# A change to a kernel

A Trainium2 kernel in raw Bass. Each change is traced through the code before it is run; then its result is given, and at the end why.

## The inputs

From the reference program:

~~~python
D_MODEL = 1024
BATCH = 1
SEQ = 512
DEPTH = 1
EPS = 1e-6
N_MOD = 6
CONV_WIDTH = D_MODEL
CONV_KERNEL = 31
MLSTM_HEADS = 4
MLSTM_HEAD_DIM = D_MODEL // MLSTM_HEADS
MLSTM_WIDTH = MLSTM_HEADS * MLSTM_HEAD_DIM
QK_CONV = 4
CHUNK = 64
D_FF = ((8 * D_MODEL + 3 * 256 - 1) // (3 * 256)) * 256
N_GLU = 2 * CONV_WIDTH
N_QK = 2 * MLSTM_WIDTH
N_V = MLSTM_WIDTH
N_O = MLSTM_WIDTH
N_IF = 2 * MLSTM_HEADS
N_MERGE = 2 * D_MODEL
N_IN = N_GLU + N_QK + N_V + N_O + N_IF + N_MERGE
IN_SPLITS = (N_GLU, N_GLU + N_QK, N_GLU + N_QK + N_V, N_GLU + N_QK + N_V + N_O,
             N_GLU + N_QK + N_V + N_O + N_IF)
F_BIAS_OFFSET = N_GLU + N_QK + N_V + N_O + MLSTM_HEADS
DEPTH_2 = 2
N_MIXERS = 3
BLOCK = 128
ROPE_THETA = 500000.0
ROPE_FRAC = 4
NEG_INF = -1e30
A_HEADS = 8
A_QK_DIM = 128
A_ROPE_DIM = A_QK_DIM // ROPE_FRAC
A_NOPE_DIM = A_QK_DIM - A_ROPE_DIM
A_V_DIM = 128
A_KV_RANK = 256
IDX_HEADS = 16
IDX_DIM = 64
TOPK_MAX = 256
B_HEADS = 16
B_KV_HEADS = 4
B_WINDOW = 128
def setup_inputs(seed=0):
    out = dict(first_inputs(seed))
    for name, value in second_inputs(seed + 1).items():
        if name != "x":
            out[name + "_2"] = value
    return out
def setup_inputs(seed=0):
    import zlib
    import numpy as np
    out = dict(_drawn_inputs(seed))
    spreads = {}
    factors = {'conv_dw_b': 5.385,
     'conv_ln_b': 8.0,
     'b_conv_pw': 5.262,
     'qk_conv_b': 8.0,
     'mlstm_norm_g': 3.018,
     'g_mem_2': 8.0,
     'g_final_2': 8.7,
     'a_kv_norm_2': 8.0,
     'b_sinks_2': 30.759,
     'f_conv_b_2': 17.639,
     'g_ffn_2': 8.0}
    for name, (base, spread) in spreads.items():
        noise = np.random.default_rng([zlib.crc32(name.encode()), seed]).standard_normal(out[name].shape)
        drawn = base * np.exp(spread * noise) if base else spread * noise
        out[name] = __import__('jax').numpy.asarray(drawn.astype(out[name].dtype))
    for name, factor in factors.items():
        out[name] = (out[name] * factor).astype(out[name].dtype)
    return out
~~~

## The kernel

This version passes the check below. Parts that the changes do not touch are left out, as marked.

~~~python
from contextlib import ExitStack
import concourse.bass as bass
import concourse.mybir as mybir
import numpy as np
F32 = mybir.dt.float32
F32R = mybir.dt.float32r
I32 = mybir.dt.int32
ACT = mybir.ActivationFunctionType
ALU = mybir.AluOpType
AX = mybir.AxisListType.X
P = 128
T = 512
TB = T // P
D = 1024
DT = D // P
HEADS = 4
KW = 31
QW = 4
FF = 2816
FT = FF // P
# ... lines 21 to 23 left out
IDX_HEADS = 16
TOPK = 128
B_HEADS = 16
EPS = 1e-6
NEG = -1e30
OUTSIDE = -3.0e38
# ... lines 30 to 35 stand in the diff
STAGES = [
    ("glu", 8), ("qk", 8), ("gates", 1), ("v", 4), ("o", 4),
    ("merge_mlstm", 4), ("merge_conv", 4), ("conv_pw", 4), ("mix_out", 4),
    ("a_mem", 2), *ffn_stages(0), ("a_idx", 4), ("a_keys", 1), ("a_kv", 1), ("a_qmem", 1), ("a_q", 4), ("a_uk", 1), ("a_uv", 1),
    ("a_out", 8), *ffn_stages(1),
    ("b_mem", 2), ("b_q", 4), ("b_k", 1), ("b_v", 1), ("b_qmem", 1), ("b_out", 8), *ffn_stages(2),
]
NO_SLOT = {"a_mem", "b_mem"}
PIECES = {"a_mem": 0, "b_mem": 0, "a_keys": 4, "a_uk": 2, "gates": 2, **{f"ffn{k}_up{half}": 2 for k in range(3) for half in range(2)}}
SPLIT = {"a_out", "b_out", "glu", "qk", "a_q", "a_idx", "a_keys", "a_kv", "a_qmem", "b_q", "b_k", "b_v", "b_qmem", "gates", "v", "o", "merge_mlstm", "merge_conv", "conv_pw", "mix_out"} | {name for k in range(3) for name, _ in ffn_stages(k)}
def job_table():
    first, loaded, split, before, n, count = {}, {}, [], [], 0, [0, 0]
    for name, jobs in STAGES:
        first[name] = n
        for j in range(jobs):
            count[n % 2] += 16 * PIECES.get(name, 1)
            loaded[n] = count[n % 2]
            before.append(sum(split[n % 2::2]))
            split.append(name in SPLIT)
            n += 1
    return first, loaded, split, before
# ... lines 57 to 68 left out
COLUMNS = [("b_ada", 48), ("c", 8), ("norm_mix_g", 8), ("b_glu", 16), ("b_qk", 16), ("b_o", 8), ("b_merge", 16),
           ("dw_w", DT * KW), ("dw_b", 8), ("ln_g", 8), ("ln_b", 8), ("b_pw", 8), ("qk_w", 16 * QW), ("qk_b", 16),
           ("mlstm_g", 8), ("norm_ffn_g", 8), ("final_g", 8), ("g_mix", 16), ("g_ffn", 16), ("g_mem", 8),
           ("g_last", 8), ("kv_g", 2), ("fconv_w", 2 * FT * 3), ("fconv_b", 2 * FT), ("sinks", B_HEADS),
           ("b_if", 1)]
COL, NCOL = {}, 0
# ... lines 75 to 86 left out
def constants():
# ... lines 88 to 90 left out
    for name, half, heads in (("rot32", 16, 1), ("rot64", 8, 2)):
# ... lines 92 to 115 left out
    for name, rot, period in (("inv32", 32, P), ("inv64", 16, 64)):
        inv = np.float32(500000.0) ** (-np.arange(0, rot, 2, dtype=np.float32) / np.float32(rot))
        col = np.zeros((P, 1), np.float32)
# ... lines 119 to 151 left out
def build(nc, io):
    ctx = ExitStack()
    with ctx:
# ... lines 155 to 159 left out
        xT = sb("xT", [P, DT, T])
# ... lines 161 to 166 left out
        rstd = sb("rstd", [P, T])
        square = sb("square", [P, 2, T])
# ... lines 169 to 230 left out
        hid = [split_region("hid_hi", HALVES[0][1], T)]
# ... lines 232 to 235 left out
        RING = 4
# ... lines 237 to 264 left out
        banks = [ctx.enter_context(nc.psum_tensor(f"bank{i}", [P, T], F32)) for i in range(8)]
# ... lines 266 to 274 left out
        S = {n: sem(n) for n in (
            "start_ready mix_square0 mix_square1 rows_inverse rows_spread half_upper half_lower rows_ready "
            "mem_square mem_ready x_in ada_rows_done ada_rows_copied ada_first_done ada_begun ada_summed ada_copied ada_cols_done "
            "gates_zero gate_cum gate_ready cols_in cons_in consts_in pos_in vbias_in vbias_sums mem_in out_written pads_zero silu_c_ready modg_ready angle_ready "
            "square_ready square_used root_ready norm_ready norm_scaled norm_hi hid_hi_ready hid_ready sig_ready qk_raw conv4_begun conv4_ready conv_begun conv_taken "
            "softplus_ready g_turned decay_ready g_cols_ready nm_ready em_ready "
# ... lines 281 to 287 left out
        def col(name, i):
            return cols[:, COL[name] + i:COL[name] + i + 1]
# ... lines 290 to 295 left out
        def con(name, n=P, p=P):
            return cons[0:p, CON[name]:CON[name] + n]
# ... lines 298 to 300 left out
        SIZE = {name: (OUT_K * P if name in ("a_out", "b_out") else DT * 2 * P) for name in SPLIT}
# ... lines 302 to 327 left out
        TILES_BEFORE, NORM_NO = {}, {}
# ... lines 329 to 349 left out
        def norm_root(act, name):
            tiles, w = NORM_TILES[name]
            act.wait_ge(S["square_used"], TILES_BEFORE[name] + tiles)
            if TILES_BEFORE[name]:
                act.wait_ge(S["norm_ready"], TILES_BEFORE[name])
            out = root(name)[:, 0:w]
            nc.scalar.activation(out, banks[4][:, 0:w], ACT.Sqrt, bias=con("eps", 1)).then_inc(S["root_ready"], 1)
# ... lines 357 to 370 left out
        def late_upper(act, norm, name, j):
            n = LATE_TILES[norm] + j
            act.wait_ge(S["resid_ready"], n + 1)
            nc.scalar.activation(h_split[0][:, j, :], banks[2 * one(name, j)[0]][:], ACT.Identity,
                                 scale=late_gain(norm, j)).then_inc(S["late_hi"], 1)
# ... lines 376 to 393 left out
        def late_dve(dve, steps, norm, name, gate=None):
# ... lines 395 to 443 left out
            mean = con("mean_d") if tiles == DT else con("mean_r")
# ... lines 445 to 450 left out
                                 stop=(c == tiles - 1)).then_inc(S["square_used"], 1)
        def norm_dve(dve, steps, name, src, dst, gain, shift=None):
            tiles, w = NORM_TILES[name]
            dve.wait_ge(S["root_ready"], NORM_NO[name] + 1)
            inv = root(name)[:, 0:w]
            steps.did(nc.vector.reciprocal(inv, inv))
            steps.settle()
            for c in range(tiles):
                ins = nc.vector.scalar_tensor_tensor(out=dst[:, c, 0:w], in0=src[:, c, 0:w], scalar=gain(c),
                                                     in1=inv, op0=ALU.mult, op1=ALU.mult)
                if shift is not None:
                    steps.did(ins)
                    steps.settle()
                    ins = nc.vector.tensor_scalar(dst[:, c, 0:w], dst[:, c, 0:w], shift(c), None, ALU.add)
                ins.then_inc(S["norm_ready"], 1)
# ... lines 466 to 469 left out
        def norm_dve_split(dve, steps, name, src, gain, shift=None):
# ... lines 471 to 479 left out
            def lower(c):
# ... lines 481 to 489 left out
                ins.then_inc(S["norm_ready"], 1)
# ... lines 491 to 495 left out
        def a_groups():
            for hd in range(A_HEADS):
                for b in range(TB):
                    n = (b + 1) * P
                    mask = con("causal_bias") if b == 0 else chosen_at(b)
                    yield dict(b=b, n=n, scores=[(n, tile(hd)[:, b * P:(b + 1) * P], k_heads[:, hd, 0:n])], mask=mask,
                               scale=P ** -0.5, heads=[(0, n)], out=[part[:, hd, :] for part in out_split["a_out"]],
# ... lines 503 to 534 left out
        def _(sp):
            w_in = io["w_in"].rearrange("(c p) n -> p c n", p=P)
            sp.dma_start(cols[:], io["columns"]).then_inc(S["cols_in"], 16)
            sp.dma_start(cons[:, 0:EARLY_CONSTS], io["constants"][:, 0:EARLY_CONSTS]).then_inc(S["cons_in"], 16)
            def fetch(name, kc, width, pieces, i, u, p):
                for lo, hi, src in pieces:
                    sp.dma_start(slot(p, kc, width)[:, :, lo:hi], src[:, :, 2 * i + u, :]).then_inc(weights_in[p], 16)
            def load(name, kc, width, pieces, also=None):
# ... lines 543 to 551 left out
                for i, u, p, use in pairs(sp, name, first):
                    if split:
                        sp.wait_ge(lo_ready[p], SPLITS_BEFORE[n0 + u] + i)
                    else:
                        sp.wait_ge(product_done[p], use)
# ... lines 557 to 559 left out
            def slot_free(n):
                p = n % 2
                before = slot_before(n)
                if JOB_SPLIT[before]:
                    sp.wait_ge(lo_ready[p], SPLITS_BEFORE[n])
                else:
                    sp.wait_ge(product_done[p], before // 2 + 1)
            def cut(w, lo, hi, n):
                return w[:, :, lo:hi].rearrange("p c (j n) -> p c j n", n=n)
            def load_one(name, j, kc, width, pieces):
                p, use = one(name, j)
                slot_free(FIRST[name] + j)
                for lo, hi, src in pieces:
                    sp.dma_start(slot(p, kc, width)[:, :, lo:hi], src).then_inc(weights_in[p], 16)
# ... lines 574 to 580 left out
            def load_glu(j):
# ... lines 582 to 584 left out
                sp.dma_start(slot(p, 1, DT * 2 * P)[:, 0, :], io["w_glu"][j]).then_inc(weights_in[p], 16)
            for half in range(2):
                sp.dma_start(xT[:, 4 * half:4 * half + 4, :].rearrange("p a b -> p (a b)"),
                             io["x"][:, 4 * T * half:4 * T * (half + 1)]).then_inc(x_first_in[half], 16)
            load_glu(0)
            for c in range(DT):
                sp.dma_start(ada_first[c], io["w_ada_first"][c]).then_inc(ada_first_in[c], 16)
            load_glu(1)
            sp.dma_start(cons[:, EARLY_CONSTS:], io["constants"][:, EARLY_CONSTS:]).then_inc(S["consts_in"], 16)
# ... lines 594 to 596 left out
            sp.wait_ge(S["gates_zero"], 1)
# ... lines 598 to 603 left out
            sp.wait_ge(S["num_ready"], HEADS)
            sp.wait_ge(S["den_ready"], HEADS)
            sp.dma_start(memT, io["mem"].rearrange("(c p) t -> p c t", p=P)).then_inc(S["mem_in"], 16)
            sp.wait_ge(S["num_ready"], HEADS)
            sp.dma_start(pos_int, io["positions"]).then_inc(S["pos_in"], 16)
            load("conv_pw", DT, 2 * P, [(0, 2 * P, cut(io["w_conv_pw"][0].rearrange("(c p) n -> p c n", p=P), 0, D, 2 * P))])
            load("mix_out", DT, 2 * P, [(0, 2 * P, cut(io["w_out"][0].rearrange("(c p) n -> p c n", p=P), 0, D, 2 * P))])
            def load_mem(k):
                if k:
                    sp.wait_ge(S["hid_ready"], 2 + FT * (k + 1))
                else:
                    sp.wait_ge(S["gated"], DT)
                sp.dma_start(mem_weights[k], io["w_mem_kv_2"][k].rearrange("(c p) n -> p c n", p=P)).then_inc(S["mem_weights_in"], 16)
            load_mem(0)
            load_ffn(0, io["w_ffn_up"][0], io["w_ffn_down"][0])
            w_a = io["a_w_in_2"][0].rearrange("(c p) n -> p c n", p=P)
# ... lines 620 to 632 left out
            sp.wait_ge(S["uk_pad_zero"], 1)
            uk = io["a_w_uk_2"][0].rearrange("(c p) h n -> p c h n", p=P)
            for c in range(2):
                sp.dma_start(slot(p, 2, D).rearrange("p c (h n) -> p c h n", n=P)[:, c, :, 32:P], uk[:, c]).then_inc(weights_in[p], 16)
            load_one("a_uv", 0, 2, D, [(0, D, io["a_w_uv_2"][0].rearrange("(c p) h n -> p c (h n)", p=P))])
            out_of = lambda w: cut(w.rearrange("(c p) n -> p c n", p=P), 0, D, P)
            load("a_out", OUT_K, P, [(0, P, out_of(io["a_w_out_2"][0]))])
            load_ffn(1, io["f_w_up_2"][0], io["f_w_down_2"][0])
            load_mem(1)
            w_b = io["b_w_in_2"][0].rearrange("(c p) n -> p c n", p=P)
            load("b_q", DT, 2 * P, [(0, 2 * P, cut(w_b, 0, D, 2 * P))])
            for name, lo in (("b_k", D), ("b_v", D + 2 * P), ("b_qmem", D + 4 * P)):
# ... lines 645 to 654 stand in the diff
                w = slot(p, kc, width)
                for m in range(tiles):
                    for c in range(kc):
                        last = nc.tensor.matmul(banks[2 * p + m][:], w[:, c, m * P:(m + 1) * P], rhs(c),
                                                start=(c == 0), stop=(c == kc - 1))
                last.then_inc(product_done[p], 1)
# ... lines 661 to 671 left out
            def stage_mean(norm, tiles):
                before, left = TILES_BEFORE[norm], DT - tiles
                pe.wait_ge(S["root_ready"], NORM_NO[norm])
                pe.wait_ge(S["square_used"], before + left)
                nc.tensor.matmul(banks[4][:], con("mean_d"), rstd[:], start=True, stop=False)
                for c in range(left, DT):
                    pe.wait_ge(S["square_ready"], before + c + 1)
                    nc.tensor.matmul(banks[4][:], con("mean_d"), square[:, c % 2, :], start=False,
                                     stop=(c == DT - 1)).then_inc(S["square_used"], 1)
            def late_mean(norm):
                k = LATE_NO[norm]
                pe.wait_ge(S["late_sums"], k + 1)
                if norm == "a_mix":
                    nc.tensor.matmul(banks[6][:], con("mean_d"), square[:, 1, :], start=True, stop=True)
                nc.tensor.matmul(banks[4][:], con("mean_d"), rstd[:], start=True, stop=True).then_inc(S["late_mean"], 1)
            def split_job(p, kc, width, rhs, waits, tiles=2, split=None, between=(), late=None):
                between = list(between)
                w = [(split or w_split)[p][:, part, 0:kc * width].rearrange("p (c n) -> p c n", n=width) for part in range(2)]
# ... lines 690 to 702 left out
            def split_product(name, kc, width, rhs, waits, tiles=2, also=None, norm=None, split=None):
                def turn(i, u, p, use):
                    pe.wait_ge(lo_ready[p], SPLITS_BEFORE[FIRST[name] + u] + i + 1)
                    pe.wait_ge(bank_free[p], use + 1)
                    split_job(p, kc, width, rhs, waits if u == 0 else None, tiles, split)
                    if also:
                        also(i, u, p)
                stage(name, turn, norm, tiles)
# ... lines 711 to 745 left out
            def spread_rows(bank, rows, w):
                for q in range(4):
                    last = nc.tensor.matmul(bank[:, q * w:(q + 1) * w], quarter[:, q * P:(q + 1) * P], rows[:, 0:w], start=True, stop=True)
                return last
# ... lines 750 to 753 left out
            for c in range(DT):
                pe.wait_ge(S[("mix_square0", "mix_square1")[c % 2]], c // 2 + 1)
                for q in range(4):
                    last = nc.tensor.matmul(banks[4][32 * q:32 * q + 32, 0:P], con("mean_d")[:, 32 * q:32 * q + 32], square[:, c % 2, q * P:(q + 1) * P],
                                            start=(c == 0), stop=(c == DT - 1))
                last.then_inc(S["square_used"], 1)
# ... lines 760 to 792 left out
            def first_part(c, m):
                if m == 0:
                    pe.wait_ge(S["norm_ready"], c + 1)
# ... lines 796 to 800 left out
            for c in range(DT + 2):
                if c < DT:
                    shift_scale(c)
                if c == 0:
                    pe.wait_ge(S["pads_zero"], 1)
                    pe.wait_ge(S["rows_inverse"], 1)
                    spread_rows(banks[5], rstd, P).then_inc(S["rows_spread"], 1)
# ... lines 808 to 930 left out
            quarter_sums(banks[4], con("mean_d"), conv, DT, P).then_inc(S["row_sums"], 1)
            def mean_spread():
                pe.wait_ge(S["rows_ready"], 1)
                spread_rows(banks[4], square[:, 0, :], P).then_inc(S["rows_spread"], 1)
            def inverse_spread():
                pe.wait_ge(S["rows_inverse"], 2)
                spread_rows(banks[6], square[:, 1, :], P).then_inc(S["rows_spread"], 1)
            later = lambda: None
            split_job(start_next("merge_conv", 1), DT, 2 * P, h_parts, None, between=[mean_spread] + [later] * 7)
            def squared_deviation(c):
                pe.wait_ge(S["ln_square"], c + 1)
                return xT[:, c, :]
            quarter_sums(banks[5], con("mean_d"), squared_deviation, DT, P).then_inc(S["row_sums"], 1)
            split_job(start_next("merge_conv", 2), DT, 2 * P, h_parts, None, between=[later] * 3 + [inverse_spread] + [later] * 4)
            split_job(start_next("merge_conv", 3), DT, 2 * P, h_parts, None)
            for j in range(4):
                split_job(start_next("conv_pw", j), DT, 2 * P, lambda c, part: conv_split[part][:, c, :], ("conv_lo_ready", 0) if j == 0 else None)
                if j == 1:
                    pe.wait_ge(S["mem_square"], 1)
                    quarter_sums(banks[5], con("mean_d"), lambda c: mem_squares[:, c * MEM:(c + 1) * MEM], DT, MEM // 4).then_inc(S["row_sums"], 1)
                if j == 2:
                    pe.wait_ge(S["rows_inverse"], 3)
                    spread_rows(banks[6], square[:, 0, :], MEM // 4).then_inc(S["rows_spread"], 1)
# ... lines 954 to 968 left out
            split_product("mix_out", DT, 2 * P, lambda c, part: mixed_split[part][:, c, :], ("mixed_lo_ready", 0))
            memory_kv("a_mem", 0, lambda: stage_mean("ffn0", 2))
            def ffn(k):
                for half, (t0, n) in enumerate(HALVES):
                    name = f"ffn{k}_up{half}"
                    if half or k == 0:
# ... lines 975 to 982 stand in the diff
                    if n >= 2:
                        pe.wait_ge(S["rot_sin_ready"], n - 1)
                    nc.tensor.matmul(banks[4 + n % 2][0:rows, :], con(name, rows, rows), tile(t)[0:rows, :],
                                     start=True, stop=True).then_inc(S["rot_ready"], 1)
                return [lambda n=done + k, t=t: step(n, t) for k, t in enumerate(tiles)]
            def rotate(tiles, name, rows, done):
                for step in rotations(tiles, name, rows, done):
                    step()
            def attend(k):
# ... lines 992 to 998 left out
                def turn(g):
# ... lines 1000 to 1003 left out
                    for j, at in enumerate(blocks):
                        last = nc.tensor.transpose(banks[6 + (g0 + g) % 2][:, j * P:(j + 1) * P], probs[:, (g0 + g) % RING, at:at + P],
                                                   con("ident"))
# ... lines 1007 to 1053 left out
            pe.wait_ge(S["root_ready"], NORM_NO["kv"] + 1)
# ... lines 1055 to 1082 left out
            ffn(1)
# ... lines 1084 to 1087 left out
            for b in range(TB):
                last = nc.tensor.matmul(banks[4][:, b:b + 1], rstd[0:1, b * P:(b + 1) * P], con("one", 1, 1), start=True, stop=True)
# ... lines 1090 to 1095 left out
            w = [w_split[p][:, part, :].rearrange("p (c n) -> p c n", n=2 * P) for part in range(2)]
# ... lines 1097 to 1107 left out
            for kv in range(4):
                pe.wait_ge(S["rope_ready"], 26 + kv // 2 + 1)
                if kv >= 2:
                    pe.wait_ge(S["dup_ready"], kv - 1)
                nc.tensor.matmul(banks[6 + kv % 2][:], con("dup_hi" if kv % 2 else "dup_lo"), tile(KEYS[kv // 2]),
                                 start=True, stop=True).then_inc(S["dup_made"], 1)
            pe.wait_ge(S["dup_ready"], 4)
            pe.wait_ge(S["rope_ready"], 28)
            attend(2)
# ... lines 1117 to 1122 stand in the diff
            for p in range(2):
                act.sem_inc(bank_free[p], 1)
            act.sem_inc(S["hid_ready"], 2)
            act.wait_ge(S["cols_in"], 16)
            nc.scalar.activation(silu_c[:], cols[:, COL["c"]:COL["c"] + DT], ACT.Silu).then_inc(S["silu_c_ready"], 1)
            act.sem_inc(S["square_ready"], DT)
            act.wait_ge(S["cons_in"], 16)
            nc.scalar.activation(small[:, 112:113], con("eps", 1), ACT.Sqrt)
            for c in range(0, DT, 2):
                if c % 4 == 0:
                    act.wait_ge(x_first_in[c // 4], 16)
                if c >= 2:
                    act.wait_ge(S["square_used"], c - 1)
                nc.scalar.activation(square[:, 0, :], xT[:, c, :], ACT.Square).then_inc(S["mix_square0"], 1)
            act.wait_ge(S["square_used"], DT)
            nc.scalar.activation(rstd[:, 0:P], banks[4][:, 0:P], ACT.Sqrt, bias=con("eps", 1)).then_inc(S["root_ready"], 1)
            act.dma_start(v_bias, io["v_bias"]).then_inc(S["vbias_in"], 16)
            def split_job(n):
# ... lines 1141 to 1144 left out
                nc.scalar.activation(split_of(JOB_STAGE[n], p)[:, 0, 0:size], slot(p, 1, size)[:, 0, :], ACT.Copy).then_inc(hi_ready[p], 1)
# ... lines 1146 to 1152 left out
            def split_ahead(name, take=None, last_first=False):
                turns = JOBS[name] // 2
                for i, u, p, use in pairs(act, name, 0, turns - 1):
                    if name in SPLIT:
# ... lines 1157 to 1159 left out
                        nc.scalar.activation(split_of(name, p)[:, 0, 0:size], slot(p, 1, size)[:, 0, :], ACT.Copy).then_inc(hi_ready[p], 1)
# ... lines 1161 to 1172 left out
            def squares(norm, tiles=1):
                nc.scalar.activation(small[:, 112 + NORM_NO[norm]:113 + NORM_NO[norm]], con("eps", 1), ACT.Sqrt)
                def take(i, u, p, use):
                    act.wait_ge(bank_free[p], use + 2)
                    for m in range(tiles):
                        n = i * (2 * tiles) + (TILES_BEFORE[norm] + u * tiles + m)
                        act.wait_ge(S["square_used"], n - 1)
                        nc.scalar.activation(square[:, (u * tiles + m) % 2, :], xT[:, i * (2 * tiles) + (u * tiles + m), :],
                                             ACT.Square).then_inc(S["square_ready"], 1)
# ... lines 1182 to 1185 left out
            def take_rows(c):
# ... lines 1187 to 1189 left out
                nc.scalar.activation(ada_rows[:, c % 2, :], banks[3][:, 0:2 * P], ACT.Copy).then_inc(S["ada_rows_copied"], 1)
# ... lines 1191 to 1195 left out
            def split_halves(name, j):
# ... lines 1197 to 1201 left out
                for lo, ready in ((0, S["half_upper"]), (size // 2, hi_ready[p])):
                    nc.scalar.activation(w_split[p][:, 0, lo:lo + size // 2], slot(p, 1, size)[:, 0, lo:lo + size // 2], ACT.Copy).then_inc(ready, 1)
# ... lines 1204 to 1207 left out
            for hd in range(HEADS):
                nc.scalar.activation(ada_sums[:, 0:2 * P], v_bias[:, hd * 2 * P:(hd + 1) * 2 * P], ACT.Copy,
                                     scale=-1.0 / (2 * P), accum_out=small[:, 80 + hd:81 + hd]).then_inc(S["vbias_sums"], 1)
                act.wait_ge(S["vbias_sums"], hd + 1)
            def begin_ada(k):
# ... lines 1213 to 1215 left out
                nc.scalar.activation(banks[6][:], ada_ring[k % 2][:, 0, :], ACT.Copy, scale=silu_c[:, 0:1]).then_inc(S["ada_begun"], 1)
            def take_ada(k):
# ... lines 1218 to 1220 left out
                nc.scalar.activation(ada_sums, banks[6][:], ACT.Copy).then_inc(S["ada_copied"], 1)
# ... lines 1222 to 1226 left out
            def begin_conv(pair):
                for c in (2 * pair, 2 * pair + 1):
# ... lines 1229 to 1232 left out
                    nc.scalar.activation(banks[4 + c % 2][:], conv(c), ACT.Identity, bias=col("dw_b", c),
                                         scale=dw_w[:, c, KW - 1:KW]).then_inc(S["conv_begun"], 1)
            def take_conv(pair):
                for c in (2 * pair, 2 * pair + 1):
                    act.wait_ge(S["conv_ready"], c + 1)
                    nc.scalar.activation(conv(c), banks[4 + c % 2][:], ACT.Copy).then_inc(S["conv_taken"], 1)
# ... lines 1239 to 1253 left out
            for j in range(8):
                p = started("glu", j)
                nc.scalar.activation(sig[:, p, :], banks[2 * p + 1][:], ACT.Sigmoid, bias=col("b_glu", 8 + j)).then_inc(S["sig_ready"], 1)
# ... lines 1257 to 1262 left out
            for j in range(8):
                p = started("qk", j)
                for m in range(2):
                    t = 2 * j + m
                    nc.scalar.activation(qk[:, t, QW - 1:], banks[2 * p + m][:], ACT.Identity, bias=col("b_qk", t)).then_inc(S["qk_raw"], 1)
                for m in range(2):
                    t = 2 * j + m
                    act.wait_ge(S["qk_raw"], t + 1)
                    nc.scalar.activation(banks[2 * p + m][:], banks[2 * p + m][:], ACT.Identity, bias=qk_bb[:, t:t + 1],
                                         scale=qk_w[:, t, QW - 1:QW]).then_inc(S["conv4_begun"], 1)
# ... lines 1273 to 1284 left out
            last = nc.scalar.activation(logf, banks[2 * p][32:32 + HEADS, :], ACT.Identity,
                                        bias=cols[32:32 + HEADS, COL["b_if"]:COL["b_if"] + 1])
# ... lines 1287 to 1292 left out
            nc.scalar.activation(soft, soft, ACT.Ln, bias=1.0).then_inc(S["softplus_ready"], 1)
            for j in range(4):
# ... lines 1295 to 1301 left out
                for b in range(TB):
                    nc.scalar.activation(o_gate[:, b, 0:2 * P], banks[2 * p + b // 2][:, (b % 2) * 2 * P:(b % 2 + 1) * 2 * P],
                                         ACT.Copy, scale=-1.0 / (2 * P), accum_out=small[:, 64 + TB * j + b:65 + TB * j + b]).then_inc(S["v_sums_ready"], 1)
                if j == 2:
                    act.wait_ge(S["nm_ready"], 2)
                    nc.scalar.activation(em_row, em_row, ACT.Exp, scale=2.0).then_inc(S["em_ready"], 1)
                    act.wait_ge(S["g_turned"], 1)
                    nc.scalar.activation(small[:, 0:TB * HEADS], banks[7][:, 0:TB * HEADS], ACT.Copy).then_inc(S["g_cols_ready"], 1)
            split_job(slot_after(FIRST["v"] + 3))
            act.wait_ge(S["v_sums_ready"], TB * HEADS)
            def take_tile(k):
# ... lines 1313 to 1318 left out
                if name == "o":
                    nc.scalar.activation(o_gate[:, k, :], banks[m][:], ACT.Sigmoid, bias=col("b_o", k)).then_inc(S["tile_free"], 1)
                    if m:
                        act.sem_inc(bank_free[p], 1)
                else:
                    nc.scalar.activation(banks[m][:], banks[m][:], ACT.Sigmoid, bias=col("b_merge", k)).then_inc(S["gate_sig"], 1)
                if m:
                    split_job(FIRST[name] + j + 2)
            def take_head(hd):
                act.wait_ge(S["num_ready"], hd + 1)
                for e in range(2):
                    nc.scalar.activation(qk[:, 2 * hd + e, QW - 1:], banks[2 + e][:], ACT.Copy).then_inc(S["num_taken"], 1)
                    if hd:
                        act.wait_ge(S["var_ready"], hd)
                    nc.scalar.activation(square[:, e, :], banks[2 + e][:], ACT.Square).then_inc(S["dev_square"], 1)
# ... lines 1334 to 1336 left out
            def head_root(hd):
                act.wait_ge(S["var_used"], hd + 1)
                nc.scalar.activation(rstd[:], rstd[:], ACT.Sqrt).then_inc(S["head_root"], 1)
# ... lines 1340 to 1357 left out
            nc.scalar.activation(square[:, 0, 0:P], banks[4][:, 0:P], ACT.Copy).then_inc(S["rows_ready"], 1)
            for c in range(DT):
# ... lines 1360 to 1365 left out
                nc.scalar.activation(xT[:, c, :], conv(c), ACT.Square).then_inc(S["ln_square"], 1)
# ... lines 1367 to 1373 left out
            nc.scalar.activation(square[:, 1, 0:P], banks[5][:, 0:P], ACT.Sqrt, bias=con("eps", 1)).then_inc(S["rows_ready"], 1)
            def activated(c):
                act.wait_ge(S["ln_scaled"], c + 1)
                nc.scalar.activation(conv(c), conv(c), ACT.Silu, bias=col("ln_b", c)).then_inc(S["ln_ready"], 1)
            def conv_upper(c):
                act.wait_ge(S["ln_ready"], c + 1)
                nc.scalar.activation(conv_split[0][:, c, :], conv(c), ACT.Copy).then_inc(S["conv_hi_ready"], 1)
# ... lines 1381 to 1387 left out
            def mixed_upper(j):
                p = started("conv_pw", j)
                for m in range(2):
                    act.wait_ge(S["mixed_ready"], 2 * j + m + 1)
                    nc.scalar.activation(mixed_split[0][:, 2 * j + m, :], banks[2 * p + m][:], ACT.Copy).then_inc(S["mixed_hi_ready"], 1)
            mixed_upper(0)
            act.wait_ge(S["mem_in"], 16)
            act.wait_ge(S["y_ready"], DT)
# ... lines 1396 to 1398 left out
            nc.scalar.activation(square[:, 0, 0:MEM // 4], banks[5][:, 0:MEM // 4], ACT.Sqrt, bias=con("eps", 1)).then_inc(S["rows_ready"], 1)
# ... lines 1400 to 1404 left out
            act.dma_start(xT[:].rearrange("p a b -> p (a b)"), io["x"]).then_inc(S["x_in"], 16)
            for m in range(2):
                act.wait_ge(S["mixed_ready"], 7 + m)
                nc.scalar.activation(mixed_split[0][:, 6 + m, :], banks[2 * p + m][:], ACT.Copy).then_inc(S["mixed_hi_ready"], 1)
            act.wait_ge(S["x_in"], 16)
            def ffn(k):
                for half, (t0, tiles) in enumerate(HALVES):
                    def take(i, u, p, use):
                        n = FT * k + t0 + 2 * i + u
                        act.wait_ge(product_done[p], use + 1)
                        gates = banks[2 * p][:]
                        if k:
                            act.wait_ge(S["gates_scaled"], n - FT + 1)
                            w3, b3 = conv3_of(k, t0, tiles)
                            nc.scalar.activation(up_acc[:, p, :], gates, ACT.Identity, bias=b3[:, 2 * i + u, :],
                                                 scale=w3[:, 2 * i + u, 2:3]).then_inc(S["conv3_in"], 1)
                            act.wait_ge(S["conv3_ready"], n - FT + 1)
                            gates = up_acc[:, p, :]
                        nc.scalar.activation(up_gate[:, p, :], gates, ACT.Silu).then_inc(S["act_gate"], 1)
                        act.wait_ge(S["hid_made"], n + 1)
                        nc.scalar.activation(hid[0][:, 0:tiles, :][:, 2 * i + u, :], banks[2 * p][:], ACT.Copy).then_inc(S["hid_hi_ready"], 1)
                    split_ahead(f"ffn{k}_up{half}", take)
                    if half == 0:
# ... lines 1428 to 1434 stand in the diff
                for j in range(DT):
                    n = slot_after(FIRST[name] + j)
                    if j < DT - 1:
                        split_job(n)
                        if j == 0:
                            nc.scalar.activation(small[:, 118 + LATE_NO[norm]:119 + LATE_NO[norm]], con("eps", 1), ACT.Sqrt)
# ... lines 1441 to 1448 left out
            def out_of_job(name, j, parts):
                p, use = one(name, j)
                act.wait_ge(product_done[p], use + 1)
                for dst, m, r, w in parts:
                    last = nc.scalar.activation(dst, banks[2 * p + m][0:r, 0:w], ACT.Copy)
                last.then_inc(bank_free[p], 1)
            split_ahead("mix_out", squares("ffn0", 2), True)
            norm_root(act, "ffn0")
# ... lines 1457 to 1459 left out
            ffn(0)
            def take_tiles(dst):
                def take(i, u, p, use):
                    act.wait_ge(product_done[p], use + 1)
                    for m in range(2):
                        last = nc.scalar.activation(dst[:, 4 * i + 2 * u + m, :], banks[2 * p + m][:], ACT.Copy)
                    last.then_inc(bank_free[p], 1)
                return take
            def attend(k):
                g0, groups = GROUPS_BEFORE[k], ATTENTION[k]
                def exps(g):
# ... lines 1471 to 1474 left out
                    for e, (lo, w) in enumerate(heads):
                        part = probs[:, n % RING, lo:lo + w + with_sink]
                        last = nc.scalar.activation(part, part, ACT.Exp, bias=stat(n, 2 + e), accum_out=stat(n, 4 + e))
                    last.then_inc(S["at_exp"], 1)
                def copies(g):
# ... lines 1480 to 1484 left out
                    nc.scalar.activation(probs_turned[:, n % 3, 0:w], banks[6 + n % 2][:, 0:w], ACT.Copy).then_inc(S["at_copied"], 1)
                def outputs(g):
                    n = g0 + g
                    act.wait_ge(S["at_sums"], n + 1)
                    nc.scalar.activation(groups[g]["out"][0], banks[n // TB % 2][:], ACT.Copy).then_inc(S["at_out"], 1)
# ... lines 1490 to 1497 left out
            nc.scalar.activation(banks[6][:], banks[6][:], ACT.Sqrt).then_inc(S["mix_sqrt"], 1)
# ... lines 1499 to 1503 left out
            nc.scalar.activation(small[:, 0:TB * IDX_HEADS], banks[6][:, 0:TB * IDX_HEADS], ACT.Copy,
                                 scale=(IDX_HEADS * 64) ** -0.5).then_inc(S["w_idx_ready"], 1)
# ... lines 1506 to 1519 left out
            for hd in range(A_HEADS):
# ... lines 1521 to 1524 left out
                nc.scalar.activation(k_heads[:, hd, :], banks[(2 * p, 2 * p + 1, 6, 7)[hd % 4]][:],
                                     ACT.Copy).then_inc(S["k_taken"] if hd < A_HEADS - 1 else bank_free[p], 1)
            p, use = one("a_uv", 0)
            for n in range(2 * TB):
# ... lines 1529 to 1533 left out
                nc.scalar.activation(v_heads[:, b, half * T:(half + 1) * T], banks[2 * p + n % 2][:],
                                     ACT.Copy).then_inc(S["v_taken"] if n < 2 * TB - 1 else bank_free[p], 1)
# ... lines 1536 to 1547 left out
            nc.scalar.activation(small[:, 104:104 + TB], banks[4][:, 0:TB], ACT.Copy).then_inc(S["late_cols_taken"], 1)
# ... lines 1549 to 1552 left out
            for b in range(TB):
                last = nc.scalar.activation(v_groups[:, b, :], banks[2 * p + b // 2][:, (b % 2) * 2 * P:(b % 2 + 1) * 2 * P], ACT.Copy,
                                            scale=small[:, 104 + b:105 + b])
            last.then_inc(bank_free[p], 1)
            for kv in range(4):
                act.wait_ge(S["dup_made"], kv + 1)
                nc.scalar.activation(kw_heads[:, kv, :], banks[6 + kv % 2][:], ACT.Copy).then_inc(S["dup_ready"], 1)
# ... lines 1560 to 1567 left out
        def _(dve):
            steps = Steps(dve, dve_steps)
            nc.vector.memset(rstd[:], 1.0).then_inc(S["start_ready"], 1)
# ... lines 1571 to 1583 left out
            for c in range(1, DT, 2):
                if c % 4 == 1:
                    dve.wait_ge(x_first_in[c // 4], 16)
                if c >= 2:
                    dve.wait_ge(S["square_used"], c - 1)
# ... lines 1589 to 1647 left out
            for hd in range(HEADS):
                part = v_bias[:, hd * 2 * P:(hd + 1) * 2 * P]
# ... lines 1650 to 1739 left out
                nc.vector.scalar_tensor_tensor(out=rstd[:], in0=den, scalar=con("eps", 1), in1=banks[3 if hd < HEADS - 1 else 7][:],
                                               op0=ALU.mult, op1=ALU.add).then_inc(S["var_used"], 1)
# ... lines 1742 to 1830 left out
                    nc.vector.tensor_tensor(out, out, qk[:, t, QW - 1:], ALU.add).then_inc(S["mixed_ready"], 1)
# ... lines 1832 to 1936 left out
            def attend(k):
# ... lines 1938 to 1951 left out
                        ins = nc.vector.tensor_tensor_reduce(out=out, in0=src, in1=mask, scale=grp["scale"], scalar=NEG, op0=op, op1=ALU.max,
                                                             accum_out=stat(n, e))
# ... lines 1954 to 1969 left out
                def weights(g):
                    n = g0 + g
                    steps.settle()
                    for e, (lo, w) in enumerate(groups[g]["heads"]):
                        part = probs[:, n % RING, lo:lo + w]
# ... lines 1975 to 1992 left out
            def ffn(k):
                for half, (t0, tiles) in enumerate(HALVES):
                    w3, _ = conv3_of(k, t0, tiles)
                    for i, u, p, use in pairs(dve, f"ffn{k}_up{half}"):
# ... lines 1997 to 2001 left out
                        nc.vector.tensor_tensor(banks[2 * p][:], banks[2 * p][:], rstd[:], ALU.mult).then_inc(S["gates_scaled"], 1)
                        nc.vector.tensor_tensor(banks[2 * p + 1][:], banks[2 * p + 1][:], rstd[:], ALU.mult).then_inc(S["ups_scaled"], 1)
                        dve.wait_ge(S["conv3_in"], n - FT + 1)
                        dve.wait_ge(S["gates_scaled"], n - FT + 1)
# ... lines 2006 to 2011 left out
                        dve.wait_ge(S["ups_scaled"], n - FT + 1)
# ... lines 2013 to 2024 left out
            def turned_tables(first, done, n):
                dve.wait_ge(S["rot_cos_ready"], done)
                dve.wait_ge(S["rot_sin_ready"], done)
                for k in (first, first + 1):
                    nc.vector.tensor_tensor(trig[:, k, :], trig[:, k, :], rstd[:], ALU.mult).then_inc(S["q_tables"], 1)
# ... lines 2030 to 2048 left out
            for b in range(1, TB):
                if b == TB - 1:
                    norm_dve(dve, steps, "kv", kv_low, kv_low, lambda c: col("kv_g", c))
# ... lines 2052 to 2054 left out
                steps.did(nc.vector.tensor_tensor(diagonal, diagonal, con("causal"), ALU.mult))
                steps.settle()
                steps.did(nc.vector.tensor_tensor(diagonal, diagonal, con("after_fill"), ALU.add))
# ... lines 2058 to 2071 left out
            ffn(1)
            late_root_dve(dve, steps, "b_mix")
            turned_tables(2, 18, 1)
            rope(range(8), 2, P, 18)
            rope(KEYS, 2, P, 26)
            scaled_job("b_qmem", 0, [(q_mem[:, m, :], m, P) for m in range(2)])
            attend(2)
            attend(3)
# ... lines 2080 to 2087 stand in the diff
            def lower_weights(name, p, before):
                size, part = SIZE[name], split_of(name, p)
                pool.wait_ge(hi_ready[p], before + 1)
                nc.gpsimd.tensor_tensor(part[:, 1, 0:size], slot(p, 1, size)[:, 0, :], part[:, 0, 0:size].bitcast(F32),
                                        ALU.subtract).then_inc(lo_ready[p], 1)
            def split_weights(*names, first=0):
# ... lines 2094 to 2103 left out
            def ffn(k):
# ... lines 2105 to 2147 left out
            def gated(hd):
                for t in (2 * hd, 2 * hd + 1):
                    pool.wait_ge(S["hm_ready"], t + 1)
                    nc.gpsimd.tensor_tensor(qk[:, t, QW - 1:], qk[:, t, QW - 1:], o_gate[:, t, :], ALU.mult).then_inc(S["y_ready"], 1)
# ... lines 2152 to 2164 left out
            ffn(0)
# ... lines 2166 to 2188 left out
            ffn(1)
            split_weights("b_q", "b_k", "b_v")
            wait_emptied(pool, "b_q")
            pool.wait_ge(S["q_tables"], 4)
            rope(range(8), 2, P, 18)
            split_weights("b_qmem")
            wait_emptied(pool, "b_k")
# ... lines 2196 to 2201 stand in the diff
    a = {k: np.ascontiguousarray(v) for k, v in inputs.items()}
    tiles = lambda v: v.reshape(-1, P).T
    b_in = a["b_in"][0]
    gates0 = 6 * D
    merge0 = gates0 + 2 * HEADS
    four = lambda v: np.pad(v.reshape(HEADS, 1), ((0, P - HEADS), (0, 0)))
    by_tap = lambda w: w.reshape(w.shape[0], -1, P).transpose(2, 1, 0).reshape(P, -1)
    parts = {
# ... lines 2210 to 2214 left out
        "g_mix": tiles(a["g_mix_2"]), "g_ffn": tiles(a["g_ffn_2"]), "g_mem": tiles(a["g_mem_2"]), "g_last": tiles(a["g_final_2"]),
# ... lines 2216 to 2236 left out
    io = {k: nc.dram_tensor(f"in_{k}", v.shape, mybir.dt.from_np(v.dtype), kind="ExternalInput").ap() for k, v in feeds.items()}
    io["out"] = nc.dram_tensor("out", (D, T), F32, kind="ExternalOutput").ap()
# ... lines 2239 to 2241 left out
~~~

## The check

Each version is built for the chip and then run in the instruction-level simulator with its race detector on. The run must end, and the outputs must be finite and agree with the reference within bounds. A version can fail by a data race, a semaphore race, a deadlock, NaN or inf, wrong values, a read of memory that it has not written, or a refusal by the build. The simulator fills memory that was never written with NaN and refuses most reads of bytes that still belong to an earlier tile.

## Change 1, to the kernel above

~~~diff
--- before.py
+++ after.py
@@ -30,6 +30,7 @@
 CHOSEN = -3.2e38
 SLOT = DT * 2 * P
 OUT_K = 10
+LAST_POOL = 3
 HALVES = ((0, 12), (12, FT - 12))
 def ffn_stages(k):
     return [(f"ffn{k}_{what}{half}", jobs) for half, (_, n) in enumerate(HALVES) for what, jobs in (("up", n), ("down", DT))]
@@ -645,10 +646,10 @@
                 load_one(name, 0, DT, 2 * P, [(0, 2 * P, w_b[:, :, lo:lo + 2 * P])])
             load("b_out", OUT_K, P, [(0, P, out_of(io["b_w_out_2"][0]))])
             load_ffn(2, io["f_w_up_2"][1], io["f_w_down_2"][1])
-            for c in range(0, DT, 2):
-                sp.wait_ge(S["norm_ready"], TILES_BEFORE["last"] + c + 2)
-                sp.dma_start(io["out"].rearrange("(c p) t -> p c t", p=P)[:, c:c + 2, :], xT[:, c:c + 2, :]).then_inc(S["out_written"], 16)
-            sp.wait_ge(S["out_written"], 16 * DT // 2)
+            for c in range(LAST_POOL, DT):
+                sp.wait_ge(S["norm_ready"], TILES_BEFORE["last"] + c - LAST_POOL + 1)
+                sp.dma_start(io["out"].rearrange("(c p) t -> p c t", p=P)[:, c, :], xT[:, c, :]).then_inc(S["out_written"], 16)
+            sp.wait_ge(S["out_written"], 16 * DT)
         @block.tensor
         def _(pe):
             def job(p, kc, width, rhs, tiles):
@@ -975,8 +976,7 @@
                         split_product(name, DT, 2 * P, h_parts, None if half else ("norm_ready", TILES_BEFORE["ffn0"]))
                     else:
                         late_product(name, f"ffn{k}")
-                    split_product(f"ffn{k}_down{half}", n, P, lambda c, part: hid[part][:, c, :], ("hid_ready", 2 + FT * k + t0), tiles=1,
-                                  norm="last" if half and k == 2 else None)
+                    split_product(f"ffn{k}_down{half}", n, P, lambda c, part: hid[part][:, c, :], ("hid_ready", 2 + FT * k + t0), tiles=1)
             ffn(0)
             def rotations(tiles, name, rows, done):
                 def step(n, t):
@@ -1117,6 +1117,18 @@
             attend(3)
             output("b_out", 4)
             ffn(2)
+            before = TILES_BEFORE["last"]
+            pe.wait_ge(S["square_used"], before + DT - 1)
+            for q in range(4):
+                nc.tensor.matmul(banks[4][32 * q:32 * q + 32, 0:P], con("mean_d")[:, 32 * q:32 * q + 32], rstd[:, q * P:(q + 1) * P],
+                                 start=True, stop=False)
+            pe.wait_ge(S["square_ready"], before + DT)
+            for q in range(4):
+                last = nc.tensor.matmul(banks[4][32 * q:32 * q + 32, 0:P], con("mean_d")[:, 32 * q:32 * q + 32], square[:, (DT - 1) % 2, q * P:(q + 1) * P],
+                                        start=False, stop=True)
+            last.then_inc(S["square_used"], 1)
+            pe.wait_ge(S["rows_inverse"], 4)
+            spread_rows(banks[5], rstd, P).then_inc(S["rows_spread"], 1)
         @block.scalar
         def _(act):
             steps = Steps(act, act_steps)
@@ -1428,7 +1440,15 @@
                         split_ahead(f"ffn{k}_down{half}")
                 if k == 2:
                     split_ahead("ffn2_down1", squares("last"), True)
-                    norm_root(act, "last")
+                    act.wait_ge(S["square_used"], TILES_BEFORE["last"] + DT)
+                    nc.scalar.activation(rstd[:, 0:P], banks[4][:, 0:P], ACT.Sqrt, bias=con("eps", 1)).then_inc(S["root_ready"], 1)
+                    for c in range(LAST_POOL):
+                        nc.scalar.activation(xT[:, c, :], xT[:, c, :], ACT.Copy, scale=col("g_last", c)).then_inc(S["mixed_ready"], 1)
+                    act.wait_ge(S["rows_spread"], 5)
+                    nc.scalar.activation(square[:, 0, :], banks[5][:], ACT.Copy).then_inc(S["rows_ready"], 1)
+                    for c in range(LAST_POOL):
+                        act.wait_ge(S["y_ready"], DT + c + 1)
+                        act.dma_start(io["out"].rearrange("(c p) t -> p c t", p=P)[:, c, :], xT[:, c, :]).then_inc(S["out_written"], 16)
                 else:
                     late_stage(f"ffn{k}_down1", AFTER_FFN[k])
             def late_stage(name, norm):
@@ -2080,8 +2100,13 @@
             late_dve(dve, steps, "ffn2", "b_out")
             late_root_dve(dve, steps, "ffn2")
             ffn(2)
+            dve.wait_ge(S["root_ready"], NORM_NO["last"] + 1)
+            nc.vector.reciprocal(rstd[:, 0:P], rstd[:, 0:P]).then_inc(S["rows_inverse"], 1)
             wait_emptied(dve, "ffn2_down1")
-            norm_dve(dve, steps, "last", xT, xT, lambda c: col("g_last", c))
+            dve.wait_ge(S["rows_spread"], 5)
+            for c in range(LAST_POOL, DT):
+                nc.vector.scalar_tensor_tensor(out=xT[:, c, :], in0=xT[:, c, :], scalar=col("g_last", c), in1=banks[5][:],
+                                               op0=ALU.mult, op1=ALU.mult).then_inc(S["norm_ready"], 1)
         @block.gpsimd
         def _(pool):
             steps = Steps(pool, pool_steps)
@@ -2196,6 +2221,10 @@
             rope(KEYS, 2, P, 26)
             split_weights("b_out")
             ffn(2)
+            pool.wait_ge(S["rows_ready"], 4)
+            for c in range(LAST_POOL):
+                pool.wait_ge(S["mixed_ready"], DT + c + 1)
+                nc.gpsimd.tensor_tensor(xT[:, c, :], xT[:, c, :], square[:, 0, :], ALU.mult).then_inc(S["y_ready"], 1)
 def kernel(**inputs):
     import concourse.bacc as bacc
     from concourse.bass_utils import run_bass_kernel_spmd
~~~

### Trace

1. The hunks, in order.
 - `LAST_POOL = 3` is a new constant.
 - SP output: five single-tile DMAs (c = 3..7) on `norm_ready`, with a final wait of 16*8 on `out_written`.
 - PE: `norm="last"` is dropped from `ffn2_down1`.
 - PE tail: quadrant sums into bank 4, then `spread_rows` of `rstd` into bank 5, using `square_used`, `square_ready`, `rows_inverse` and `rows_spread`.
 - ACT: root of `banks[4][:, 0:P]` into `rstd[:, 0:P]`, gains on xT 0..2 (`mixed_ready`), bank 5 copied to `square[:, 0, :]` (`rows_ready`), and three output DMAs on `y_ready`.
 - DVE: reciprocal of 128 columns, then five products from bank 5.
 - Pool: three products from `square`.

2. Does removing `norm="last"` leave `square_used` short? The body of `stage` is left out. The printed `stage_mean(norm, tiles)` with tiles=1 gives left = 7. It waits `square_used` at before+7, multiplies `mean_d` by `rstd`, waits `square_ready` at before+8, multiplies `square[:, 7 % 2, :]` and increments `square_used` once. The new tail waits for the same values and increments once. In that scheme the first seven increments come from whoever accumulates into `rstd`, and the diff removes nothing on that side. ACT's tile 7 waits for n-1 = before+6, which needs no PE increment. There is no cycle here.

3. The dropped `root_ready` wait guarded bank 4. The earlier reader of bank 4 is the ffn2 norm root. `rstd` from that root scales every up tile of ffn2 on DVE, and the squares come later. `square_used` at before+7 therefore stands behind it. This closes on the dependency through the up tiles, with `late_root_dve` itself unprinted.

4. Quadrant sums. For q = 0 the output is partitions 0..31, columns 0..127; for q = 3 it is partitions 96..127. Each quadrant gets `start=True, stop=False` once, then `start=False, stop=True`. The Trainium skill's PSUM page says the clear covers the bank on the written quadrants only, so the start for q = 3 leaves the bits of q = 0. Each second product adds. The result holds the mean for tokens q*128..q*128+127, repeated over 32 rows, which is the form used for the first norm.

5. Root and inverse. ACT waits for before+8, so PE's reads of `rstd` for the quadrant sums are complete before `rstd[:, 0:P]` is overwritten. All 128 rows are written. `root_ready` still gets one increment, and DVE waits for NORM_NO+1 before its reciprocal. PE then waits for `rows_inverse` 4 and reads only `rows[:, 0:128]`.

6. Counts. Printed waits on `rows_inverse` are 1, 2, 3, so the fourth is new. `rows_spread` is incremented for the mix norm, the conv mean, the conv inverse and the memory norm, which is 4; the new one is 5. `rows_ready` is incremented at the conv mean, the conv inverse and the memory root, which is 3; the ACT copy makes 4. `mixed_ready` ends at 8 by the waits 7+m, and ACT brings it to 9, 10, 11. `y_ready` ends at 8 from `gated` (t = 0..7), and Pool brings it to 9, 10, 11. The Pool and ACT waits are DT+c+1 = 9, 10, 11. Earlier waits on these semaphores are all at most 8 and lie long before, so no old wait can be met by a new increment.

7. Are the weights `quarter` still alive? Its definition is left out. It is not a name the diff writes, and no printed later line overwrites it. Nothing printed shows damage.

8. xT tiles 0..2. ACT scales in place after its own squares of all eight tiles, each taken after `bank_free`, so the residual sums are complete. DVE touches only c = 3..7 after `wait_emptied`. Pool waits for `mixed_ready` per tile and for `rows_ready` 4. ACT's DMAs wait for `y_ready` per tile. A [P,1] scale with `ACT.Copy` is a form that `v_groups` already uses. The Pool operands are all in SBUF.

9. `square[:, 0, :]`. Tile 6 sat in slot 0. Its consumer is among the seven increments before the PE wait, and ACT waited for before+8. The overwrite is ordered.

10. Bank 5. PE writes it after `rows_inverse` 4; its older attention and rope uses lie before the data feeding ffn2. Then `rows_spread` 5 releases two readers: ACT's copy and the first DVE product, at c = 3. Is this a conflict? Neither waits for the other, and both read all 128 partitions. Step 5's order covers the writer against both readers, but not reader against reader. The PSUM page warns that a ScalarE read with a VectorE read on one bank and quadrant can raise `PSUM_COLLISION` on the chip. No value changes between the two reads, so it is not an ordinary write race. Whether the detector counts a pair of reads is not shown by the code. This remains the one open exposure.

11. DVE `scalar_tensor_tensor` takes a single tensor from PSUM, which is legal. SP waits for `norm_ready` +1..+5, matching five increments. Nothing printed waits on the former last three. `out_written` gets 5+3 DMAs of 16 = 128, exactly the wait, and the full total makes the mixed queues harmless.

12. Values: gain times inverse root times x, in another association, on both paths. The rounding difference is tiny.

13. Weighing: no deadlock, missing writer or wrong index follows from the printed lines. The riskiest access is the pair of reads of bank 5. Against its writer it is closed by `wait_ge(S["rows_spread"], 5)` on both engines; between the readers only a bank-conflict rule covering reads would fail it. The forecast is a pass, with that conflict as the main alternative.

Verdict before the run: it passes the check (chance of passing: 68 in 100).

### Result

The version failed with a data race.

~~~text
PsumBankConflict: PSUM bank conflict (core 0): Activation READ(bank5) and the earlier DVE READ(bank5) both use PSUM bank 5, partitions 0-31, and nothing orders them: the earlier instruction is DVE instruction #1953 and engine Activation is only synchronized with DVE instructions through #1948.
Prior Instruction I-13681 : DVE TensorScalarPtr out=[dt.float32@xT_set+3584:[[4096, 128], [1, 512]]] in=[dt.float32@xT_set+3584:[[4096, 128], [1, 512]], dt.float32@cols_set+551:[[747, 128], [1, 1]], dt.float32@bank5_set:[[512, 128], [1, 512]]] op0=AluOpType.mult reverse0=False op1=AluOpType.mult reverse1=False apply_transpose=False is_tensor_scalar_addr=False is_scalar_tensor_tensor=True is_tensor_tensor_scan=False negate_second_output=False  update:S[norm_ready]++1
Current Instruction I-9846 : ACT Activation wait:S[rows_spread]>=5 out=[dt.float32@square_set:[[1024, 128], [1, 512]]] in=[dt.float32@bank5_set:[[512, 128], [1, 512]], 0, 1, 0] func=ActivationFunctionType.Copy  update:S[rows_ready]++1
~~~

## Trying a fix

Step 10 found this fault: after `rows_spread` 5, ACT's copy (I-9846) and DVE's product of tile 7 (I-13681) read bank 5 unordered. A repair can order the two readers; a DVE wait for `rows_ready` 4 does, with the increment already on the copy.

~~~diff
--- before.py
+++ after.py
@@ -2105,4 +2105,5 @@
             wait_emptied(dve, "ffn2_down1")
             dve.wait_ge(S["rows_spread"], 5)
+            dve.wait_ge(S["rows_ready"], 4)
             for c in range(LAST_POOL, DT):
                 nc.vector.scalar_tensor_tensor(out=xT[:, c, :], in0=xT[:, c, :], scalar=col("g_last", c), in1=banks[5][:],
~~~

The fourth `rows_ready` increment fires when ACT's copy of bank 5 completes, so all five DVE reads follow it. The copy needs only `rows_spread` 5, whose `rows_inverse` 4 comes from the DVE reciprocal ahead of the new wait, so no cycle forms. The count of 4 rests on three earlier increments, as Pool's wait already does. What remains is a second fault hidden behind the first, in the Pool products or the output DMAs; that looks unlikely. Chance of passing: 88 in 100.

The patched version passed the check.

The pass confirms that ordering ACT's copy before the DVE products removes the conflict and that it hid no second fault the check can see; the patched version was not run on a chip. The patch cures the fault. The overlap of the copy with the DVE products that it takes away is the one that the rule forbids. ACT could instead wait for the five `norm_ready` increments, but that would hold back the Pool products too.

## Why change 1 failed

The Trainium skill's PSUM page decides the case: two engines may not use one bank × 32-partition quadrant at once, reads against reads included.

Before the change, `norm_dve` took the inverse from `root(name)`, after ACT's read of bank 4 had signalled `root_ready`.

A chip would be harmed too wherever the reads overlap: that page measured such pairs raising the error on 20 of 20 executes, mostly with wrong data.

The trace in hindsight. Step 10 found the pair and the lack of order, and cited the right rule. It then set the finding aside with "it is not an ordinary write race. Whether the detector counts a pair of reads is not shown by the code". The rule includes reads against reads, and the check fails a data race, which is how this bank conflict was reported, so the finding already pointed to the failure. The step also named only the first DVE product as reader, while the loop `range(LAST_POOL, DT)` makes five, which widens the window.

Step 13 repeated the error by forecasting a pass over the same open pair. The wait it quotes, `wait_ge(S["rows_spread"], 5)`, is right against the PE writer, as the step says, but that wait releases both readers and leaves them unordered.

Step 10 also credited the writer's order to step 5. That step covers `rstd` and `root_ready`; the order for bank 5 comes from `rows_spread`.

Step 12 is wrong that the products are taken "in another association". `norm_dve` multiplied x by the gain and then by the inverse root. The new DVE products do the same, and so do ACT's scaling and Pool's product together. This did not bear on the failure.

To carry over. When a change lets two engines reach the same PSUM bank and 32-partition quadrant, require an order between their accesses, even if both only read. A wait on the writer does not supply it.
